# MoE scatter stage reworked: split-fp16 expert outputs with the gate folded into the PSUM evacuation, fp16 one-hot scatter matrix, new scaling, semaphores and SBUF layout

A Trainium2 kernel in raw Bass, reviewed for correctness before it was run.

## The reference

~~~python
import math
import jax, jax.numpy as jnp
from jax import lax
import numpy as np
D_MODEL = 1024
BATCH = 1
SEQ = 512
DEPTH = 1
N_META = 16
RET_HEADS = 4
RET_QK_HEAD = 128
RET_V_HEAD = 256
RET_CHUNK = 128
ROPE_BASE = 10000.0
HY_WIDTH = D_MODEL
HY_SHORT_CONV = 3
HY_EMB_DIM = 33
HY_FILTER_ORDER = 64
HY_FAST_DECAY_PCT = 0.3
HY_SLOW_DECAY_PCT = 1.5
HY_DECAY_TARGET = 1e-2
N_EXPERTS = 16
EC_CAPACITY = 2
D_FF_EXPERT = 2 * D_MODEL
RMS_EPS = 1e-6
RET_QK_W = RET_HEADS * RET_QK_HEAD
RET_V_W = RET_HEADS * RET_V_HEAD
IN_SPLITS = (RET_QK_W, RET_QK_W, RET_V_W, RET_V_W, 3 * HY_WIDTH, D_MODEL, D_MODEL)
IN_PROJ_W = sum(IN_SPLITS)
kernel_name = 'hybrid_retention_hyena_ecmoe_encoder'
def rms_norm(x, g):
    xf = x.astype(jnp.float32)
    y = xf * lax.rsqrt(jnp.mean(xf * xf, axis=-1, keepdims=True) + RMS_EPS)
    return (y * g.astype(jnp.float32)).astype(x.dtype)
def rotary(x, pos):
    half = x.shape[-1] // 2
    inv = ROPE_BASE ** (-jnp.arange(half, dtype=jnp.float32) / half)
    ang = pos[:, None] * inv[None, :]
    cos = jnp.cos(ang)[:, None, :].astype(x.dtype)
    sin = jnp.sin(ang)[:, None, :].astype(x.dtype)
    x1, x2 = x[..., :half], x[..., half:]
    return jnp.concatenate([x1 * cos - x2 * sin, x1 * sin + x2 * cos], axis=-1)
def bidir_retention(q, k, v, log_gf, log_gb):
    B, T, H, _ = q.shape
    dt = q.dtype
    C = RET_CHUNK
    pad = (-T) % C
    n = (T + pad) // C
    def to_chunks(a):
        a = jnp.pad(a, ((0, 0), (pad, 0), (0, 0), (0, 0)))
        return a.reshape(B, n, C, H, a.shape[-1]).transpose(0, 3, 1, 2, 4)
    qc, kc, vc = to_chunks(q), to_chunks(k), to_chunks(v)
    i = jnp.arange(C, dtype=jnp.float32)
    diff = i[:, None] - i[None, :]
    lf = log_gf[:, None, None]
    lb = log_gb[:, None, None]
    mask = jnp.exp(jnp.where(diff >= 0, lf * diff, -lb * diff)).astype(dt)
    scores = jnp.einsum('bhncd,bhned->bhnce', qc, kc) * mask[None, :, None]
    intra = jnp.einsum('bhnce,bhned->bhncd', scores, vc)
    w_end = jnp.exp(log_gf[:, None] * (C - 1 - i)[None, :]).astype(dt)
    w_start = jnp.exp(log_gb[:, None] * i[None, :]).astype(dt)
    a_f = jnp.einsum('bhncd,hc,bhnce->nbhde', kc, w_end, vc)
    a_b = jnp.einsum('bhncd,hc,bhnce->nbhde', kc, w_start, vc)
    dec_f = jnp.exp(log_gf * C).astype(dt)
    dec_b = jnp.exp(log_gb * C).astype(dt)
    def states(a, dec, reverse):
        def step(s, a_n):
            return s * dec[None, :, None, None] + a_n, s
        _, ss = lax.scan(step, jnp.zeros_like(a[0]), a, reverse=reverse)
        return ss
    s_f = states(a_f, dec_f, False)
    s_b = states(a_b, dec_b, True)
    qw_f = jnp.exp(log_gf[:, None] * (i + 1.0)[None, :]).astype(dt)
    qw_b = jnp.exp(log_gb[:, None] * (C - i)[None, :]).astype(dt)
    cross = (jnp.einsum('bhncd,hc,nbhde->bhnce', qc, qw_f, s_f)
             + jnp.einsum('bhncd,hc,nbhde->bhnce', qc, qw_b, s_b))
    o = (intra + cross).transpose(0, 2, 3, 1, 4).reshape(B, n * C, H, -1)
    return o[:, pad:]
def head_rms_norm(o, g):
    of = o.astype(jnp.float32)
    y = of * lax.rsqrt(jnp.mean(of * of, axis=-1, keepdims=True) + RMS_EPS)
    return (y * g.astype(jnp.float32).reshape(o.shape[2], o.shape[3])).astype(o.dtype)
def short_conv_centred(u, w, b):
    T = u.shape[1]
    half = HY_SHORT_CONV // 2
    up = jnp.pad(u, ((0, 0), (half, half), (0, 0)))
    return sum(up[:, j:j + T] * w[j] for j in range(HY_SHORT_CONV)) + b
def hyena_filters(T, w1, b1, w2, b2, w3, b3, freq, w4):
    f32 = jnp.float32
    t = jnp.arange(T, dtype=f32)
    t_norm = t / (T - 1)
    bands = (HY_EMB_DIM - 1) // 2
    fr = jnp.linspace(1e-4, bands - 1, bands, dtype=f32)
    ang = (2.0 * math.pi * t / T)[:, None] * fr[None, :]
    feat = jnp.concatenate([t_norm[:, None], jnp.cos(ang), -jnp.sin(ang)], axis=-1)
    fq = freq.astype(f32)
    hdn = jnp.sin(fq * (feat @ w1.astype(f32) + b1.astype(f32)))
    hdn = jnp.sin(fq * (hdn @ w2.astype(f32) + b2.astype(f32)))
    hdn = jnp.sin(fq * (hdn @ w3.astype(f32) + b3.astype(f32)))
    filt = (hdn @ w4.astype(f32)).reshape(T, 2, HY_WIDTH)
    max_decay = math.log(HY_DECAY_TARGET) / HY_FAST_DECAY_PCT
    min_decay = math.log(HY_DECAY_TARGET) / HY_SLOW_DECAY_PCT
    deltas = jnp.linspace(min_decay, max_decay, HY_WIDTH, dtype=f32)
    window = jnp.exp(-t_norm[:, None] * jnp.abs(deltas)[None, :])
    filt = filt * window[:, None, :]
    return filt[:, 0], filt[:, 1]
def bidir_fftconv(z, h_f, h_b):
    T = z.shape[1]
    n = 2 * T
    g = jnp.concatenate([h_f, jnp.zeros((1, h_f.shape[1]), jnp.float32), h_b[:0:-1]], axis=0)
    zf = jnp.fft.rfft(z.astype(jnp.float32), n=n, axis=1)
    gf = jnp.fft.rfft(g, n=n, axis=0)
    y = jnp.fft.irfft(zf * gf[None], n=n, axis=1)[:, :T]
    return y.astype(z.dtype)
def expert_choice_moe(xn, w_router, w_gate, w_up, w_down):
    B, T, _ = xn.shape
    cap = EC_CAPACITY * T // N_EXPERTS
    logits = jnp.einsum('btd,de->bte', xn, w_router).astype(jnp.float32)
    aff = jax.nn.softmax(logits, axis=-1)
    gate, idx = lax.top_k(jnp.swapaxes(aff, 1, 2), cap)
    bidx = jnp.arange(B)[:, None, None]
    xe = xn[bidx, idx]
    hid = jax.nn.silu(jnp.einsum('becd,edf->becf', xe, w_gate)) * jnp.einsum('becd,edf->becf', xe, w_up)
    ye = jnp.einsum('becf,efd->becd', hid, w_down) * gate[..., None].astype(xn.dtype)
    return jnp.zeros_like(xn).at[bidx, idx].add(ye)
def setup_inputs(seed: int = 0) -> dict:
    key = jax.random.key(seed)
    ks = iter(jax.random.split(key, 40))
    f32 = jnp.float32
    L = DEPTH
    def nrm(shape, scale):
        return jax.random.normal(next(ks), shape, f32) * scale
    hh = jnp.arange(RET_HEADS, dtype=f32)
    decay_base = jnp.log(2.0 ** (5.0 + hh) - 1.0)
    return {
        'x': nrm((BATCH, SEQ, D_MODEL), 1.0),
        'meta_tokens': nrm((N_META, D_MODEL), 1.0),
        'norm1_g': 1.0 + nrm((L, D_MODEL), 0.01),
        'w_in': nrm((L, D_MODEL, IN_PROJ_W), D_MODEL ** -0.5),
        'ret_decay_fwd': decay_base[None] + nrm((L, RET_HEADS), 0.1),
        'ret_decay_bwd': decay_base[None] + nrm((L, RET_HEADS), 0.1),
        'ret_head_norm_g': 1.0 + nrm((L, RET_V_W), 0.01),
        'w_ret_out': nrm((L, RET_V_W, D_MODEL), RET_V_W ** -0.5),
        'hy_conv_w': nrm((L, HY_SHORT_CONV, 3 * HY_WIDTH), HY_SHORT_CONV ** -0.5),
        'hy_conv_b': nrm((L, 3 * HY_WIDTH), 0.01),
        'hy_filt_w1': nrm((L, HY_EMB_DIM, HY_FILTER_ORDER), HY_EMB_DIM ** -0.5),
        'hy_filt_b1': nrm((L, HY_FILTER_ORDER), 0.01),
        'hy_filt_w2': nrm((L, HY_FILTER_ORDER, HY_FILTER_ORDER), HY_FILTER_ORDER ** -0.5),
        'hy_filt_b2': nrm((L, HY_FILTER_ORDER), 0.01),
        'hy_filt_w3': nrm((L, HY_FILTER_ORDER, HY_FILTER_ORDER), HY_FILTER_ORDER ** -0.5),
        'hy_filt_b3': nrm((L, HY_FILTER_ORDER), 0.01),
        'hy_filt_freq': 1.0 + nrm((L, HY_FILTER_ORDER), 0.01),
        'hy_filt_w4': nrm((L, HY_FILTER_ORDER, 2 * HY_WIDTH), 0.1 * HY_FILTER_ORDER ** -0.5),
        'hy_skip': nrm((L, HY_WIDTH), 1.0),
        'w_hy_out': nrm((L, HY_WIDTH, D_MODEL), HY_WIDTH ** -0.5),
        'w_o': nrm((L, D_MODEL, D_MODEL), D_MODEL ** -0.5),
        'norm2_g': 1.0 + nrm((L, D_MODEL), 0.01),
        'w_router': nrm((L, D_MODEL, N_EXPERTS), D_MODEL ** -0.5),
        'w_exp_gate': nrm((L, N_EXPERTS, D_MODEL, D_FF_EXPERT), D_MODEL ** -0.5),
        'w_exp_up': nrm((L, N_EXPERTS, D_MODEL, D_FF_EXPERT), D_MODEL ** -0.5),
        'w_exp_down': nrm((L, N_EXPERTS, D_FF_EXPERT, D_MODEL), D_FF_EXPERT ** -0.5),
        'final_norm_g': 1.0 + nrm((D_MODEL,), 0.01),
    }
def reference(x, meta_tokens, norm1_g, w_in, ret_decay_fwd, ret_decay_bwd, ret_head_norm_g, w_ret_out,
              hy_conv_w, hy_conv_b, hy_filt_w1, hy_filt_b1, hy_filt_w2, hy_filt_b2, hy_filt_w3, hy_filt_b3,
              hy_filt_freq, hy_filt_w4, hy_skip, w_hy_out, w_o, norm2_g, w_router, w_exp_gate, w_exp_up,
              w_exp_down, final_norm_g):
    B = x.shape[0]
    meta = jnp.broadcast_to(meta_tokens[None].astype(x.dtype), (B, N_META, D_MODEL))
    h = jnp.concatenate([meta, x], axis=1)
    T = h.shape[1]
    pos = jnp.arange(T, dtype=jnp.float32)
    offs = np.cumsum(IN_SPLITS)[:-1].tolist()
    for l in range(DEPTH):
        xn = rms_norm(h, norm1_g[l])
        proj = xn @ w_in[l]
        q, k, v, g_ret, u_hy, gate_a, gate_b = jnp.split(proj, offs, axis=-1)
        q = rotary(q.reshape(B, T, RET_HEADS, RET_QK_HEAD), pos)
        k = rotary(k.reshape(B, T, RET_HEADS, RET_QK_HEAD), pos) * (RET_QK_HEAD ** -0.5)
        v = v.reshape(B, T, RET_HEADS, RET_V_HEAD)
        o = bidir_retention(q, k, v,
                            jax.nn.log_sigmoid(ret_decay_fwd[l].astype(jnp.float32)),
                            jax.nn.log_sigmoid(ret_decay_bwd[l].astype(jnp.float32)))
        o = head_rms_norm(o, ret_head_norm_g[l]).reshape(B, T, RET_V_W)
        y_a = (jax.nn.silu(g_ret) * o) @ w_ret_out[l]
        uc = short_conv_centred(u_hy, hy_conv_w[l], hy_conv_b[l])
        x0, x1, vh = jnp.split(uc, 3, axis=-1)
        h_f, h_b = hyena_filters(T, hy_filt_w1[l], hy_filt_b1[l], hy_filt_w2[l], hy_filt_b2[l],
                                 hy_filt_w3[l], hy_filt_b3[l], hy_filt_freq[l], hy_filt_w4[l])
        z = x1 * vh
        y_b = (x0 * (bidir_fftconv(z, h_f, h_b) + z * hy_skip[l])) @ w_hy_out[l]
        mixed = jax.nn.sigmoid(gate_a) * y_a + jax.nn.sigmoid(gate_b) * y_b
        h = h + mixed @ w_o[l]
        h = h + expert_choice_moe(rms_norm(h, norm2_g[l]), w_router[l], w_exp_gate[l],
                                  w_exp_up[l], w_exp_down[l])
    return rms_norm(h, final_norm_g)[:, N_META:]
_drawn_inputs = setup_inputs
def setup_inputs(seed=0):
    import zlib
    import numpy as np
    out = dict(_drawn_inputs(seed))
    spreads = {}
    factors = {'norm1_g': 4.359,
     'ret_head_norm_g': 64.0,
     'hy_conv_b': 5.168,
     'hy_filt_b1': 8.0,
     'hy_filt_b2': 8.0,
     'hy_filt_b3': 8.0,
     'hy_filt_freq': 8.0,
     'norm2_g': 40.832,
     'final_norm_g': 31.413}
    for name, (base, spread) in spreads.items():
        noise = np.random.default_rng([zlib.crc32(name.encode()), seed]).standard_normal(out[name].shape)
        drawn = base * np.exp(spread * noise) if base else spread * noise
        out[name] = __import__('jax').numpy.asarray(drawn.astype(out[name].dtype))
    for name, factor in factors.items():
        out[name] = (out[name] * factor).astype(out[name].dtype)
    return out
~~~

## The kernel before

This version passed the check below.

Parts that the change does not touch are left out, as marked.

~~~python
from contextlib import ExitStack
import concourse.bass as bass
from concourse import mybir
F32 = mybir.dt.float32
F16 = mybir.dt.float16
BF16 = mybir.dt.bfloat16
U32 = mybir.dt.uint32
ALU = mybir.AluOpType
ACT = mybir.ActivationFunctionType
AX_X = mybir.AxisListType.X
D, SEQ, NMETA, HEADS, DK, DV = 1024, 512, 16, 4, 128, 256
T = SEQ + NMETA
E, FF = 16, 2048
CAP = 2 * T // E
ROUNDS = -(-CAP // 8)
EPS = 1e-6
KD = D // 128
TS = [(0, NMETA)] + [(NMETA + 128 * i, 128) for i in range(SEQ // 128)]
NT = len(TS)
CUT = TS[3][0]
P0 = 512 - CUT
CW = 256
HALF = 512
UW = TS[-1][0] + T
U0 = TS[-1][0]
W_S = 2.0 ** 8
Z_S = 2.0 ** -2
F_S = 2.0 ** 6
G_S = 2.0 ** -8
YA_S = 2.0 ** -4
YB_S = 2.0 ** -6
MIX_S = 2.0 ** -4
HID_S = 2.0 ** -6
MAGIC = 1.5 * 2.0 ** 23
TWO_PI = 6.283185307179586
PI_HI = 6.28125
PI_LO = TWO_PI - PI_HI
PI_IN = 3.1415925
C_G1, C_RG, C_CW, C_CB, C_SK, C_DF, C_DB, C_WR, N_PAR = 0, 8, 16, 88, 112, 120, 124, 128, 256
C_TOK, C_EPS, N_CON = 0, 5, 8
F_W1, F_W2, F_W3, F_B, F_FQ, N_FP = 0, 64, 128, 192, 195, 196
def chunk_list():
    out = []
    for hf in range(2):
        for part in (1, 2, 0):
            out += [("w_in", 3072 + D * part + HALF * hf + CW * c) for c in range(2)]
# ... lines 47 to 55 left out
CHUNKS = chunk_list()
NCH = len(CHUNKS)
C_Q, C_V, C_GR, C_A, C_B, C_O = 12, 16, 20, 24, 32, 40
AHEAD = 3
MOE_CH = 12
SLOTS = 6
def job_list():
# ... lines 63 to 108 left out
    for c in range(4):
        for i in range(2):
            add(("GB", 2 * c + i), "gate_ready", KD + 2 * c + i + 1)
        for i in range(2):
            add(("YB", 2 * c + i), "mix_b", 2 * c + i + 1)
    for c in range(4):
        for k in range(NT):
            add(("WO", c, k), "h_add", c * NT + k + 1)
    for j in range(KD):
        add(("XT", j), "xt_evac", j + 1)
    add(("L",), "logits_in", 2)
    add(("AT",), "work_in", 1)
    add(("C",), "cols_in", 1)
    for i in range(2):
        add(("R", i), "idx_row", i + 1)
    return jobs
JOBS = job_list()
AT = {name: n for n, (name, _, _) in enumerate(JOBS)}
NJ = len(JOBS)
LAST_JOB = []
for _n in range(NCH):
    if _n < C_Q:
        _hf, _r = divmod(_n, 6)
        _part, _c = divmod(_r, 2)
        LAST_JOB.append(AT[("U", _hf, _part, 2 * _c + 1)])
# ... lines 134 to 142 left out
        LAST_JOB.append(AT[(("YA" if _n < C_B else "YB") if _o else _g, 2 * _c + 1)])
    else:
        LAST_JOB.append(AT[("WO", _n - C_O, NT - 1)])
SEMS = ("consts filt_params dft_fwd dft_inv win tables rows2 h_tok h_again g_rows moe_consts out_stored "
        "rms1_sq rms1_root rms1_inv hs_ready x_hi x_split border conv_w "
        "raw_hi raw_lo tile_done filt_arg filt_red sin_ready "
        "u_evac u_step u_used filt_win filt_sum filt_hi filt_lo g_evac z_ready zt_hi zt_split "
        "z_skip z_mul p_sum p_hi p_lo y_done yb_prod yb_hi yb_split "
        "dec_exp dec_ln dec_neg mask_arg mask_ready rot_mul rot_a rot_ready v_evac sc_ready sq_ready rms_root rms_inv "
        "silu_ready og_ready yain_prod yain_hi yain_split gate_ready mix_a mix_b mix_sum mix_hi mix_split h_add "
        "rms2_sq rms2_root rms2_inv xn2_ready xt_evac lg_zero logits_in lg_sub lg_exp lg_aff work_in "
        "idx_found xn2_hi xn2_lo cols_in blk_ready idx_row sel_ready xe_done chain w_scaled w_split xcur_hi xcur_lo "
        "chunk_used st_ready silu_g hid_ready hidt_done hidt_hi hidt_lo ye_ready scat_done moe_add "
        "fin_sq fin_root fin_inv fin_ready").split()
def build(nc, A, out):
    ctx = ExitStack()
    with ctx:
        base = (nc.sbuf_base + 63) // 64 * 64
        SM, XN, YA, YB = 0, 4096, 4096 + 21120, 4096 + 2 * 21120
        RAW = YB + 16896
        SPL = RAW + 24576
        TOP = SPL + 24576
        END = TOP + SLOTS * 16384
        ctx.enter_context(nc.sbuf_tensor("arena", [128, (END + base - nc.sbuf_base) // 4 + 8], F32))
        def sb(name, shape, dt, off):
            return nc.alloc_sbuf_tensor_at(name, shape, dt, offset=base + off)
        S = {n: ctx.enter_context(nc.semaphore("s_" + n)) for n in SEMS}
        raw_in = [ctx.enter_context(nc.semaphore(f"s_raw_in{i}")) for i in range(3)]
        slot_in = [ctx.enter_context(nc.semaphore(f"s_slot_in{i}")) for i in range(SLOTS)]
        ps_all = ctx.enter_context(nc.psum_tensor("ps_all", [128, 4096], F32))
# ... lines 173 to 184 left out
        lsum = sb("lsum", [128, NT], F32, SM + 2784)
        vals = sb("vals", [E, 8 * ROUNDS], F32, SM + 2816)
        idxu = sb("idxu", [E, 8 * ROUNDS], U32, SM + 3104)
        idxf = sb("idxf", [E, 8 * ROUNDS], F32, SM + 3392)
        cols = sb("cols", [CAP, 2 * E], F32, SM + 3904)
        xnt = sb("xnt", [128, KD, 2, T], F16, XN)
        xn2 = sb("xn2", [128, NT, D], F32, XN)
        dft_f = sb("dft_f", [128, NT, 4, T], F16, YA)
        yain = sb("yain", [128, KD, 2, T], F16, YA)
        h = sb("h", [128, NT, D], F32, YA)
        ybin = sb("ybin", [128, KD, 2, T], F16, YB)
        xn2t = sb("xn2t", [128, KD, T], F32, YB)
        st = sb("st", [CAP, SEQ], F32, YB)
        ye = sb("ye", [CAP, D], F32, YB + 2048)
        junk2 = sb("junk2", [128, D], F32, YB + 2048 + 4096)
        hidt = sb("hidt", [128, 2, 16, CAP], F16, YB + 2048 + 8192)
        xcur = sb("xcur", [128, 2, KD, CAP], F16, XN)
        sel = sb("sel", [128, NT, CAP], F16, XN + 3072)
        hid = sb("hid", [CAP, FF], F32, XN + 4096)
        hg = sb("hg", [CAP, FF], F32, XN + 4096 + 8192)
        raw = [sb(f"raw{i}", [128, KD, CW], F32, RAW + 8192 * i) for i in range(3)]
        wsp = [sb(f"wsp{i}", [128, 2, KD, CW], F16, SPL + 8192 * i) for i in range(3)]
        g2b = sb("g2b", [128, D], F32, RAW)
        gfb = sb("gfb", [128, D], F32, RAW + 4096)
        iota = sb("iota", [128, T], F32, RAW + 8192)
        idxb = sb("idxb", [128, E * CAP], F32, RAW + 10304)
# ... lines 211 to 250 left out
        tb = [sb(f"tb{i}", [128, T], F32, TOP + 86656 + 2112 * i) for i in range(2)]
        def pair(n, a=0, b=1024, p=128):
            q = n % 4
            return ps_all[0:p, 1024 * q + a:1024 * q + b]
# ... lines 255 to 272 left out
        def _(sp):
            sp.dma_start(htok[0:NMETA, 0, :], A["meta_tokens"]).then_inc(S["h_tok"], 16)
            sp.dma_start(htok[:, 1:NT, :], A["x"][0].rearrange("(k p) d -> p k d", p=128)).then_inc(S["h_tok"], 16)
            def load_chunk(n):
# ... lines 277 to 282 left out
            for n in range(NCH):
# ... lines 284 to 301 left out
                if n == C_B + 2:
                    sp.wait_ge(S["tile_done"], AT[("YA", KD - 1)] + 1)
                    sp.dma_start(h[0:NMETA, 0, :], A["meta_tokens"]).then_inc(S["h_again"], 16)
                    sp.dma_start(h[:, 1:NT, :], A["x"][0].rearrange("(k p) d -> p k d", p=128)).then_inc(S["h_again"], 16)
            sp.wait_ge(S["raw_lo"], NCH)
            sp.dma_start(g2b[:, :], A["norm2_g"][0].partition_broadcast(128)).then_inc(S["g_rows"], 16)
            sp.dma_start(gfb[:, :], A["final_norm_g"].partition_broadcast(128)).then_inc(S["g_rows"], 16)
            sp.dma_start(iota[:, :], A["c_iota"]).then_inc(S["moe_consts"], 16)
            sp.dma_start(blk[:, :], A["c_blk"]).then_inc(S["moe_consts"], 16)
            sp.wait_ge(S["tile_done"], AT[("WO", 3, NT - 1)] + 1)
            load_first(4)
            load_first(5)
            def load(e, c, used):
                if c != 8:
                    sp.wait_ge(S["chunk_used"], used + 1 if c == 7 else used)
                sp.dma_start(moe_dst(c), moe_src(e, c)).then_inc(slot_in[c % SLOTS], 16)
            with sp.Fori(0, E - 1) as e:
# ... lines 319 to 329 left out
        def _(pool):
            nc.gpsimd.memset(ones[:, :], 1.0).then_inc(S["border"], 1)
            for hf in range(2):
                for k in range(NT):
# ... lines 334 to 339 left out
                    nc.gpsimd.tensor_tensor(tmp[2][0:p, :], tmp[0][0:p, :], tmp[1][0:p, :], ALU.add).then_inc(S["filt_sum"], 1)
                    nc.gpsimd.tensor_tensor(tmp[3][0:p, :], tmp[0][0:p, :], tmp[1][0:p, :], ALU.subtract).then_inc(S["filt_sum"], 1)
                    for i, dst in enumerate((fp_, fm_)):
                        pool.wait_ge(S["filt_hi"], 2 * n + i + 1)
# ... lines 344 to 364 left out
        def _(act):
# ... lines 366 to 392 left out
            def u_evac(u):
# ... lines 394 to 398 left out
                if u >= 2:
                    act.wait_ge(S["u_used"], u - 1)
                nc.scalar.activation(upad[u % 2][:, 1:T + 1], full(j), ACT.Copy, scale=1.0 / W_S).then_inc(S["u_evac"], 1)
                nc.scalar.activation(acc[u % 2][:, :], full(j), ACT.Identity, scale=cw[:, ct:ct + 1],
                                     bias=par[:, C_CB + ct:C_CB + ct + 1]).then_inc(S["u_evac"], 1)
            for j in range(KD):
                act.wait_ge(S["tile_done"], AT[("X", j)] + 1)
                nc.scalar.activation(xnt[:, j, 0, :], full(AT[("X", j)]), ACT.Copy,
                                     scale=par[:, C_G1 + j:C_G1 + j + 1]).then_inc(S["x_hi"], 1)
                if j == 1:
                    sine(0)
            act.wait_ge(S["conv_w"], 1)
            act.wait_ge(S["border"], 5)
            for hf in range(2):
                for part in range(3):
                    for c in range(2):
                        raw_hi(6 * hf + 2 * part + c + 2)
                        for i in (2 * c, 2 * c + 1):
                            u_evac(12 * hf + 4 * part + i)
                            if part == 2:
                                n = 4 * hf + i
                                act.wait_ge(S["yb_prod"], n + 1)
                                nc.scalar.activation(ybin[:, n, 0, :], acc[(12 * hf + 8 + i) % 2][:, :], ACT.Copy).then_inc(S["yb_hi"], 1)
                        if hf == 0 and part == 0:
                            sine(c + 1)
                    if part == 0:
                        for k in range(NT):
                            p, n = TS[k][1], hf * NT + k
                            for i, dst in enumerate((fp_, fm_)):
                                act.wait_ge(S["filt_sum"], 2 * n + i + 1)
                                nc.scalar.activation(dst[0:p, k, 0, :], tmp[2 + i][0:p, :], ACT.Copy).then_inc(S["filt_hi"], 1)
                    if part == 1:
                        for f in range(NT):
                            p, j = TS[f][1], AT[("G", hf, f)]
                            act.wait_ge(S["tile_done"], j + 1)
                            nc.scalar.activation(gsp[0:p, f, :, :].rearrange("p a n -> p (a n)"), pair(j, p=p), ACT.Copy,
                                                 scale=G_S).then_inc(S["g_evac"], 1)
                        for k in range(NT):
                            p, j = TS[k][1], AT[("ZT", hf, k)]
                            act.wait_ge(S["tile_done"], j + 1)
                            nc.scalar.activation(zt_t[0:p, k, 0, :], pair(j, 0, HALF, p), ACT.Copy, scale=Z_S).then_inc(S["zt_hi"], 1)
                        for f in range(NT):
                            p, n = TS[f][1], hf * NT + f
                            for i in range(2):
                                act.wait_ge(S["p_sum"], 2 * n + i + 1)
                                nc.scalar.activation(psp[0:p, f, 2 * i, :], tmp[2 * i][0:p, :], ACT.Copy).then_inc(S["p_hi"], 1)
            raw_hi(C_Q + 2)
            nc.scalar.activation(dec[:, 0:8], par[:, C_DF:C_DF + 8], ACT.Exp, scale=-1.0).then_inc(S["dec_exp"], 1)
            act.wait_ge(S["dec_exp"], 1)
            nc.scalar.activation(dec[:, 8:16], dec[:, 0:8], ACT.Ln, bias=ones[:, 0:1]).then_inc(S["dec_ln"], 1)
# ... lines 449 to 453 left out
            for c in range(4):
                raw_hi(C_V + 2 + c)
                for k in range(NT):
                    p, j = TS[k][1], AT[("V", c, k)]
                    act.wait_ge(S["tile_done"], j + 1)
                    nc.scalar.activation(v[0:p, k, CW * c:CW * c + CW], pair(j, 0, CW, p), ACT.Copy, scale=1.0 / W_S).then_inc(S["v_evac"], 1)
            for hh in range(HEADS):
                for j2 in range(2):
                    j = AT[("O", hh, j2)]
                    act.wait_ge(S["tile_done"], j + 1)
                    if hh:
                        act.wait_ge(S["tile_done"], AT[("N", hh - 1)] + 1)
                    nc.scalar.activation(qk[:, hh + 4 * j2, :], full(j), ACT.Copy).then_inc(S["sq_ready"], 1)
                    nc.scalar.activation(sqb[:, j2, :], full(j), ACT.Square).then_inc(S["sq_ready"], 1)
                j = AT[("N", hh)]
                act.wait_ge(S["tile_done"], j + 1)
                nc.scalar.activation(rs[:, hh, :], full(j), ACT.Sqrt, scale=1.0 / DV, bias=eps).then_inc(S["rms_root"], 1)
            for c in range(4):
                raw_hi(C_GR + 2 + c)
                for j in (2 * c, 2 * c + 1):
                    act.wait_ge(S["tile_done"], AT[("GR", j)] + 1)
                    if j >= 2:
                        act.wait_ge(S["yain_prod"], j - 1)
                    nc.scalar.activation(sgt[j % 2][:, :], full(AT[("GR", j)]), ACT.Silu, scale=1.0 / W_S).then_inc(S["silu_ready"], 1)
                    act.wait_ge(S["yain_prod"], j + 1)
                    nc.scalar.activation(yain[:, j, 0, :], tb[j % 2][:, :], ACT.Copy).then_inc(S["yain_hi"], 1)
            for c in range(4):
                raw_hi(C_A + 2 + 2 * c)
                for j in (2 * c, 2 * c + 1):
                    act.wait_ge(S["tile_done"], AT[("GA", j)] + 1)
                    if j >= 2:
                        act.wait_ge(S["mix_a"], j - 1)
                    nc.scalar.activation(sgt[j % 2][:, :], full(AT[("GA", j)]), ACT.Sigmoid, scale=1.0 / W_S).then_inc(S["gate_ready"], 1)
                raw_hi(C_A + 3 + 2 * c)
            for c in range(4):
                raw_hi(C_B + 2 + 2 * c)
                for j in (2 * c, 2 * c + 1):
# ... lines 491 to 493 left out
                    else:
                        act.wait_ge(S["mix_a"], KD)
                    nc.scalar.activation(sgt[j % 2][:, :], full(AT[("GB", j)]), ACT.Sigmoid, scale=1.0 / W_S).then_inc(S["gate_ready"], 1)
                raw_hi(C_B + 3 + 2 * c)
                for j in (2 * c, 2 * c + 1):
                    act.wait_ge(S["mix_sum"], j + 1)
                    nc.scalar.activation(mixp[:, j, 0, :], tb[j % 2][:, :], ACT.Copy).then_inc(S["mix_hi"], 1)
            raw_hi(C_O + 2)
            raw_hi(C_O + 3)
            for k, (_, p) in enumerate(TS):
# ... lines 504 to 507 left out
                act.wait_ge(S["rms2_sq"], k + 1)
                nc.scalar.activation(root[0:p, k:k + 1], ss[0:p, k:k + 1], ACT.Sqrt, bias=eps[0:p, :], scale=1.0 / D).then_inc(S["rms2_root"], 1)
            for k, (_, p) in enumerate(TS):
                act.wait_ge(S["xn2_ready"], k + 1)
                if k == 0:
                    act.wait_ge(S["tile_done"], AT[("WO", 3, NT - 1)] + 1)
                nc.scalar.activation(xn2p[0:p, k, 0, :], xn2[0:p, k, :], ACT.Copy).then_inc(S["xn2_hi"], 1)
            for j in range(KD):
                act.wait_ge(S["tile_done"], AT[("XT", j)] + 1)
                nc.scalar.activation(xn2t[:, j, :], full(AT[("XT", j)]), ACT.Copy).then_inc(S["xt_evac"], 1)
            act.wait_ge(S["lg_sub"], 1)
            nc.scalar.activation(lgs[:, :, :], lgs[:, :, :], ACT.Exp).then_inc(S["lg_exp"], 1)
            def evac_x(e):
                act.wait_ge(S["xe_done"], e + 1)
                for b in range(2):
                    src = ps_all[:, 512 * b:512 * b + 4 * CAP].rearrange("p (k c) -> p k c", k=4)
                    nc.scalar.activation(xcur[:, 0, 4 * b:4 * b + 4, :], src, ACT.Copy).then_inc(S["xcur_hi"], 1)
            def scale(e, c):
                act.wait_ge(slot_in[c % SLOTS], e * 32 + 16 * (c // SLOTS + 1))
                nc.scalar.activation(slot[c % SLOTS][:, :], slot[c % SLOTS][:, :], ACT.Copy, scale=W_S).then_inc(S["w_scaled"], 1)
            act.wait_ge(S["xn2_lo"], NT)
            evac_x(0)
            for c in range(AHEAD):
                scale(0, c)
            def moe(e, last):
                for c in range(AHEAD, 7):
                    scale(e, c)
                act.wait_ge(S["chunk_used"], e * MOE_CH + 4)
                nc.scalar.activation(hg[:, :], ps_all[0:CAP, 0:FF], ACT.Silu, scale=1.0 / W_S).then_inc(S["silu_g"], 1)
                for c in range(7, 10):
                    scale(e, c)
                if not last:
                    act.wait_ge(S["chunk_used"], e * MOE_CH + 8)
                    evac_x(e + 1)
                for b in range(3):
                    t0, t1 = 7 * b, min(16, 7 * b + 7)
                    act.wait_ge(S["hidt_done"], e * 3 + b + 1)
                    nc.scalar.activation(hidt[:, 0, t0:t1, :].rearrange("p t c -> p (t c)"),
                                         ps_all[:, 1024 + 512 * b:1024 + 512 * b + CAP * (t1 - t0)], ACT.Copy, scale=HID_S).then_inc(S["hidt_hi"], 1)
                scale(e, 10)
                scale(e, 11)
                if not last:
                    scale(e + 1, 0)
                act.wait_ge(S["chunk_used"], e * MOE_CH + 12)
                nc.scalar.activation(ye[:, :], ps_all[0:CAP, 2560:3584], ACT.Copy, scale=1.0 / (W_S * HID_S)).then_inc(S["ye_ready"], 1)
                if not last:
                    for c in range(1, AHEAD):
                        scale(e + 1, c)
            with act.Fori(0, E - 1) as e:
                moe(e, False)
            moe(E - 1, True)
            for k in range(1, NT):
                act.wait_ge(S["moe_add"], (E - 1) * 4 + k)
                if k > 1:
                    act.wait_ge(S["fin_sq"], k - 1)
                nc.scalar.activation(junk2[:, :], h[:, k, :], ACT.Square, accum_out=ss[:, k:k + 1]).then_inc(S["fin_sq"], 1)
                act.wait_ge(S["fin_sq"], k)
                nc.scalar.activation(root[:, k:k + 1], ss[:, k:k + 1], ACT.Sqrt, bias=eps, scale=1.0 / D).then_inc(S["fin_root"], 1)
        @block.vector
        def _(dve):
# ... lines 568 to 572 left out
            def raw_lo(n):
# ... lines 574 to 576 left out
                nc.vector.scalar_tensor_tensor(wsp[n % 3][:, 1, :, :], raw[n % 3][:, :, :], W_S, wsp[n % 3][:, 0, :, :],
                                               ALU.mult, ALU.subtract).then_inc(S["raw_lo"], 1)
            for i in range(2):
                nc.vector.memset(upad[i][:, 0:1], 0.0).then_inc(S["border"], 1)
                nc.vector.memset(upad[i][:, T + 1:T + 2], 0.0).then_inc(S["border"], 1)
            dve.wait_ge(S["consts"], 48)
            nc.vector.tensor_scalar(cw[:, :], par[:, C_CW + 24:C_CW + 48], 1.0 / W_S, None, ALU.mult).then_inc(S["conv_w"], 1)
            link(nc.vector.tensor_scalar(rgs[:, :], par[:, C_RG:C_RG + 8], YA_S, None, ALU.mult))
            dve.wait_ge(S["rms1_root"], 2)
            link(nc.vector.reciprocal(rinv[:, 1:NT], root[:, 1:NT]))
            link(nc.vector.reciprocal(rinv[0:NMETA, 0:1], root[0:NMETA, 0:1]))
            for k, (_, p) in enumerate(TS):
                nc.vector.tensor_scalar(htok[0:p, k, :], htok[0:p, k, :], rinv[0:p, k:k + 1], None, ALU.mult).then_inc(S["hs_ready"], 1)
            def filt_arg(l):
                j = AT[("H", l)]
# ... lines 592 to 605 left out
            for j in range(KD):
# ... lines 607 to 609 left out
                nc.vector.scalar_tensor_tensor(xnt[:, j, 1, :], full(AT[("X", j)]), par[:, C_G1 + j:C_G1 + j + 1],
                                               xnt[:, j, 0, :], ALU.mult, ALU.subtract).then_inc(S["x_split"], 1)
                if j < 2:
                    raw_lo(j)
            def conv(u):
# ... lines 615 to 628 left out
                else:
# ... lines 630 to 632 left out
                    dve.wait_ge(S["yb_hi"], n + 1)
                    nc.vector.tensor_tensor(ybin[:, n, 1, :], ac[:, :], ybin[:, n, 0, :], ALU.subtract).then_inc(S["u_used"], 1)
            for hf in range(2):
                for part in range(3):
# ... lines 637 to 642 left out
                    if part == 0:
# ... lines 644 to 646 left out
                        for k in range(NT):
# ... lines 648 to 657 left out
                            else:
                                nc.vector.tensor_tensor(tmp[1][0:p, :], pair(j, 512, 1024, p), win[0:p, k, :], ALU.mult).then_inc(S["filt_win"], 1)
                    if part == 1:
                        for k in range(NT):
                            p, n, j = TS[k][1], hf * NT + k, AT[("ZT", hf, k)]
                            dve.wait_ge(S["zt_hi"], n + 1)
                            nc.vector.scalar_tensor_tensor(zt_t[0:p, k, 1, :], pair(j, 0, HALF, p), Z_S, zt_t[0:p, k, 0, :],
                                                           ALU.mult, ALU.subtract).then_inc(S["zt_split"], 1)
                        dve.wait_ge(S["filt_lo"], 2 * NT * (hf + 1))
                        dve.wait_ge(S["filt_hi"], 2 * NT * (hf + 1))
# ... lines 668 to 732 left out
            for c in range(4):
                raw_lo(C_GR + 2 + c)
                for j in (2 * c, 2 * c + 1):
# ... lines 736 to 739 left out
                    dve.wait_ge(S["yain_hi"], j + 1)
                    nc.vector.tensor_tensor(yain[:, j, 1, :], tb[j % 2][:, :], yain[:, j, 0, :], ALU.subtract).then_inc(S["yain_split"], 1)
            for c in range(4):
                raw_lo(C_A + 2 + 2 * c)
# ... lines 744 to 749 left out
            for c in range(4):
                raw_lo(C_B + 2 + 2 * c)
                raw_lo(C_B + 3 + 2 * c)
                for j in (2 * c, 2 * c + 1):
                    dve.wait_ge(S["tile_done"], AT[("YB", j)] + 1)
                    dve.wait_ge(S["gate_ready"], KD + j + 1)
                    if j >= 2:
# ... lines 757 to 761 left out
                    dve.wait_ge(S["mix_hi"], j + 1)
                    nc.vector.tensor_tensor(mixp[:, j, 1, :], tb[j % 2][:, :], mixp[:, j, 0, :], ALU.subtract).then_inc(S["mix_split"], 1)
            raw_lo(C_O + 2)
            dve.wait_ge(S["h_again"], 32)
            for c in range(4):
                if c == 1:
                    raw_lo(C_O + 3)
                for k, (_, p) in enumerate(TS):
                    j = AT[("WO", c, k)]
                    hc = h[0:p, k, CW * c:CW * c + CW]
                    dve.wait_ge(S["tile_done"], j + 1)
                    nc.vector.scalar_tensor_tensor(hc, pair(j, 0, CW, p), 1.0 / (W_S * MIX_S), hc, ALU.mult, ALU.add).then_inc(S["h_add"], 1)
            dve.wait_ge(S["g_rows"], 32)
            for k, (_, p) in enumerate(TS):
# ... lines 776 to 780 left out
            for k, (_, p) in enumerate(TS):
                dve.wait_ge(S["xn2_hi"], k + 1)
                nc.vector.tensor_tensor(xn2p[0:p, k, 1, :], xn2[0:p, k, :], xn2p[0:p, k, 0, :], ALU.subtract).then_inc(S["xn2_lo"], 1)
            link(nc.vector.memset(lgs[:, 0, :], 0.0))
            j = AT[("L",)]
            dve.wait_ge(S["tile_done"], j + 1)
            nc.vector.tensor_copy(lgs[:, 1:NT, :].rearrange("p k e -> p (k e)"), pair(j, E, NT * E)).then_inc(S["logits_in"], 1)
            nc.vector.tensor_copy(lgs[0:NMETA, 0, :], pair(j, 0, E, NMETA)).then_inc(S["logits_in"], 1)
            dve.wait_ge(S["logits_in"], 2)
            link(nc.vector.tensor_reduce(lmax[:, :], lgs[:, :, :], AX_X, ALU.max))
            nc.vector.tensor_tensor(lgs[:, :, :], lgs[:, :, :], lmax[:, :].unsqueeze(2).to_broadcast([128, NT, E]),
                                    ALU.subtract).then_inc(S["lg_sub"], 1)
            dve.wait_ge(S["lg_exp"], 1)
            link(nc.vector.tensor_reduce(lsum[:, :], lgs[:, :, :], AX_X, ALU.add))
# ... lines 795 to 803 left out
                link(nc.vector.max(v8, work[:, :]))
                link(nc.vector.max_index(i8, v8, work[:, :]))
                if r < ROUNDS - 1:
                    link(nc.vector.match_replace(work[:, :], v8, work[:, :], -1.0))
            nc.vector.tensor_copy(idxf[:, :], idxu[:, :]).then_inc(S["idx_found"], 1)
            dve.wait_ge(S["idx_found"], 1)
            dve.wait_ge(S["moe_consts"], 32)
            nc.vector.tensor_tensor(blki[:, :, :], idxf[:, 0:CAP].unsqueeze(1).to_broadcast([E, E, CAP]),
                                    blk[:, :].rearrange("p (e c) -> p e c", e=E), ALU.mult).then_inc(S["blk_ready"], 1)
            dve.wait_ge(S["xt_evac"], KD)
            j = AT[("C",)]
            dve.wait_ge(S["tile_done"], j + 1)
            nc.vector.tensor_copy(cols[:, :], pair(j, 0, 2 * E, CAP)).then_inc(S["cols_in"], 1)
            for i in range(2):
                j = AT[("R", i)]
                dve.wait_ge(S["tile_done"], j + 1)
                nc.vector.tensor_copy(idxb[:, T * i:T * i + T], full(j)).then_inc(S["idx_row"], 1)
            dve.wait_ge(S["cols_in"], 1)
            dve.wait_ge(S["idx_row"], 2)
            def select(e):
                for k, (_, p) in enumerate(TS):
                    nc.vector.tensor_scalar(sel[0:p, k, :], idxb[0:p, bass.ds(e * CAP, CAP)], con[0:p, C_TOK + k:C_TOK + k + 1], None,
                                            ALU.is_equal).then_inc(S["sel_ready"], 1)
            select(0)
            def split_x(e):
                for b in range(2):
                    dve.wait_ge(S["xcur_hi"], e * 2 + b + 1)
                    src = ps_all[:, 512 * b:512 * b + 4 * CAP].rearrange("p (k c) -> p k c", k=4)
                    nc.vector.tensor_tensor(xcur[:, 1, 4 * b:4 * b + 4, :], src, xcur[:, 0, 4 * b:4 * b + 4, :], ALU.subtract).then_inc(S["xcur_lo"], 1)
            def split_w(e, c):
                i = c % SLOTS
                dve.wait_ge(S["w_scaled"], e * MOE_CH + c + 1)
                nc.vector.tensor_tensor(slot_lo[i], slot[i][:, :], slot_hi[i], ALU.subtract).then_inc(S["w_split"], 1)
            split_x(0)
            for c in range(AHEAD):
                split_w(0, c)
            def moe(e, last):
                nc.vector.tensor_scalar(st[:, :], iota[0:CAP, NMETA:T], cols[:, bass.ds(e, 1)], cols[:, bass.ds(e + E, 1)],
                                        ALU.is_equal, ALU.mult).then_inc(S["st_ready"], 1)
                if not last:
                    dve.wait_ge(S["xe_done"], e + 1)
                    select(e + 1)
                for c in range(AHEAD, 10):
                    split_w(e, c)
                dve.wait_ge(S["silu_g"], e + 1)
                dve.wait_ge(S["chunk_used"], e * MOE_CH + 8)
                for b in range(2):
                    w0, w1 = 1024 * b, 1024 * b + 1024
                    nc.vector.scalar_tensor_tensor(hid[:, w0:w1], ps_all[0:CAP, 2048 + w0:2048 + w1], 1.0 / W_S, hg[:, w0:w1],
                                                   ALU.mult, ALU.mult).then_inc(S["hid_ready"], 1)
                if not last:
                    split_x(e + 1)
                for b in range(3):
                    t0, t1 = 7 * b, min(16, 7 * b + 7)
                    dve.wait_ge(S["hidt_hi"], e * 3 + b + 1)
                    nc.vector.scalar_tensor_tensor(hidt[:, 1, t0:t1, :].rearrange("p t c -> p (t c)"),
                                                   ps_all[:, 1024 + 512 * b:1024 + 512 * b + CAP * (t1 - t0)], HID_S,
                                                   hidt[:, 0, t0:t1, :].rearrange("p t c -> p (t c)"), ALU.mult, ALU.subtract).then_inc(S["hidt_lo"], 1)
                split_w(e, 10)
                split_w(e, 11)
                if not last:
                    split_w(e + 1, 0)
                for k in range(1, NT):
                    dve.wait_ge(S["scat_done"], e * 4 + k)
                    b = (1024, 0)[k % 2]
                    nc.vector.tensor_tensor(h[:, k, :], ps_all[:, b:b + D], h[:, k, :], ALU.add).then_inc(S["moe_add"], 1)
                if not last:
                    for c in range(1, AHEAD):
                        split_w(e + 1, c)
            with dve.Fori(0, E - 1) as e:
                moe(e, False)
            moe(E - 1, True)
            for k in range(1, NT):
                dve.wait_ge(S["fin_root"], k)
                link(nc.vector.reciprocal(rinv[:, k:k + 1], root[:, k:k + 1]))
                dve.wait_ge(S["fin_sq"], k)
                nc.vector.scalar_tensor_tensor(h[:, k, :], h[:, k, :], rinv[:, k:k + 1], gfb[:, :], ALU.mult, ALU.mult).then_inc(S["fin_ready"], 1)
        @block.tensor
        def _(pe):
# ... lines 883 to 888 left out
            def end(ins):
                ins.then_inc(S["tile_done"], 1)
            def wide(n, p, terms, before=lambda i: None):
                for i, (l, r) in enumerate(terms):
                    before(i)
# ... lines 894 to 1096 left out
                nc.tensor.matmul(dst, l[0], hi, start=first, stop=False)
                nc.tensor.matmul(dst, l[0], lo, start=False, stop=False)
                return nc.tensor.matmul(dst, l[1], hi, start=False, stop=last)
            def moe(e, last_one):
                later = not isinstance(e, int) or e
                pe.wait_ge(S["xcur_lo"], e * 2 + 2)
                pe.wait_ge(S["xcur_hi"], e * 2 + 2)
                if later:
                    pe.wait_ge(S["moe_add"], e * 4)
                for c in range(MOE_CH):
                    i = c % SLOTS
                    if c == 4 and later:
                        pe.wait_ge(S["ye_ready"], e)
                    if c == 8:
                        if not last_one:
                            pe.wait_ge(S["silu_g"], e + 1)
                            gather(e + 1)
                        for b in range(3):
                            if b < 2:
                                pe.wait_ge(S["silu_g"], e + 1)
                                if b == 0:
                                    pe.wait_ge(S["hid_ready"], e * 2 + 1)
                                else:
                                    pe.wait_ge(S["hid_ready"], e * 2 + 2)
                            for t in range(7 * b, min(16, 7 * b + 7)):
                                j, s = divmod(t, 4)
                                dst = 1024 + 512 * b + CAP * (t - 7 * b)
                                last = nc.tensor.transpose(ps_all[:, dst:dst + CAP], hid[:, 512 * j + s:512 * j + s + 4 * 127 + 1:4], ident[0:CAP, 0:CAP])
                            last.then_inc(S["hidt_done"], 1)
                    pe.wait_ge(S["w_split"], e * MOE_CH + c + 1)
                    if c in (8, 9, 11):
                        b = {8: 1, 9: 2, 11: 3}[c]
                        pe.wait_ge(S["hidt_hi"], e * 3 + b)
                        pe.wait_ge(S["hidt_lo"], e * 3 + b)
                    if c < 8:
                        for kk in range(2):
                            k = 2 * (c % 4) + kk
                            l = [xcur[:, q, k, :] for q in range(2)]
                            for j in range(4):
                                b = 2048 * (c // 4) + 512 * j
                                last = three_w(ps_all[0:CAP, b:b + 512], l, FF * kk + 512 * j, 512, i, k == 0, k == KD - 1)
                    else:
                        for s in range(4):
                            t = 4 * (c - 8) + s
                            l = [hidt[:, q, t, :] for q in range(2)]
                            for n in range(2):
                                last = three_w(ps_all[0:CAP, 2560 + 512 * n:3072 + 512 * n], l, D * s + 512 * n, 512, i, t == 0, t == 15)
                    last.then_inc(S["chunk_used"], 1)
                pe.wait_ge(S["ye_ready"], e + 1)
                pe.wait_ge(S["st_ready"], e + 1)
                if not last_one:
                    pe.wait_ge(S["xcur_lo"], e * 2 + 4)
                for k in range(1, NT):
                    b = (1024, 0)[k % 2]
                    if k > 2:
                        pe.wait_ge(S["moe_add"], e * 4 + k - 2)
                    for n in range(2):
                        last = nc.tensor.matmul(ps_all[:, b + 512 * n:b + 512 * n + 512], st[:, 128 * (k - 1):128 * k],
                                                ye[:, 512 * n:512 * n + 512], start=True, stop=True)
                    last.then_inc(S["scat_done"], 1)
            moe(0, False)
            with pe.Fori(1, E - 1) as e:
                moe(e, False)
            moe(E - 1, True)
def shape_tables():
    import numpy as np
    f32 = np.float32
    def tiles(a):
        o = np.zeros((128, NT) + a.shape[1:], a.dtype)
        for k, (s0, p) in enumerate(TS):
            o[:p, k] = a[s0:s0 + p]
# ... lines 1168 to 1203 left out
def kernel(**inputs):
# ... lines 1205 to 1228 left out
    for n, x in arrays.items():
        x = np.ascontiguousarray(x)
        feeds[f"in_{n}"] = x
        aps[n] = nc.dram_tensor(f"in_{n}", x.shape, mb.dt.from_np(x.dtype), kind="ExternalInput").ap()
    out = nc.dram_tensor("out", (1, SEQ, D), F32, kind="ExternalOutput").ap()
# ... lines 1234 to 1237 left out
~~~

## The change

The change takes the expert scatter matmuls off fp32. The gate, together with the descaling and a new factor `YE_S`, is folded into `cols[:, E:2E]` and applied by ScalarE while it evacuates the expert output. That evacuation produces an fp32 copy `yeg` and an fp16 high half, and VectorE forms the fp16 low half. The scatter matrix `st` becomes a pure fp16 one-hot, each scatter tile accumulates a high and a low matmul, and the add into `h` removes `YE_S`.

~~~diff
--- before.py
+++ after.py
@@ -30,8 +30,9 @@
 YA_S = 2.0 ** -4
 YB_S = 2.0 ** -6
 MIX_S = 2.0 ** -4
 HID_S = 2.0 ** -6
+YE_S = 2.0 ** -4
 MAGIC = 1.5 * 2.0 ** 23
 TWO_PI = 6.283185307179586
 PI_HI = 6.28125
 PI_LO = TWO_PI - PI_HI
@@ -117,9 +118,9 @@
     for j in range(KD):
         add(("XT", j), "xt_evac", j + 1)
     add(("L",), "logits_in", 2)
     add(("AT",), "work_in", 1)
-    add(("C",), "cols_in", 1)
+    add(("C",), "cols_in", 2)
     for i in range(2):
         add(("R", i), "idx_row", i + 1)
     return jobs
 JOBS = job_list()
@@ -151,9 +152,9 @@
         "dec_exp dec_ln dec_neg mask_arg mask_ready rot_mul rot_a rot_ready v_evac sc_ready sq_ready rms_root rms_inv "
         "silu_ready og_ready yain_prod yain_hi yain_split gate_ready mix_a mix_b mix_sum mix_hi mix_split h_add "
         "rms2_sq rms2_root rms2_inv xn2_ready xt_evac lg_zero logits_in lg_sub lg_exp lg_aff work_in "
         "idx_found xn2_hi xn2_lo cols_in blk_ready idx_row sel_ready xe_done chain w_scaled w_split xcur_hi xcur_lo "
-        "chunk_used st_ready silu_g hid_ready hidt_done hidt_hi hidt_lo ye_ready scat_done moe_add "
+        "chunk_used st_ready silu_g hid_ready hidt_done hidt_hi hidt_lo ye_ready ye_lo scat_done moe_add "
         "fin_sq fin_root fin_inv fin_ready").split()
 def build(nc, A, out):
     ctx = ExitStack()
     with ctx:
@@ -193,10 +194,11 @@
         yain = sb("yain", [128, KD, 2, T], F16, YA)
         h = sb("h", [128, NT, D], F32, YA)
         ybin = sb("ybin", [128, KD, 2, T], F16, YB)
         xn2t = sb("xn2t", [128, KD, T], F32, YB)
-        st = sb("st", [CAP, SEQ], F32, YB)
-        ye = sb("ye", [CAP, D], F32, YB + 2048)
+        st = sb("st", [CAP, SEQ], F16, YB)
+        yeg = sb("yeg", [CAP, D], F32, YB + 2048)
+        ye = sb("ye", [CAP, 2, D], F16, YB + 2048 + 4096)
         junk2 = sb("junk2", [128, D], F32, YB + 2048 + 4096)
         hidt = sb("hidt", [128, 2, 16, CAP], F16, YB + 2048 + 8192)
         xcur = sb("xcur", [128, 2, KD, CAP], F16, XN)
         sel = sb("sel", [128, NT, CAP], F16, XN + 3072)
@@ -526,8 +528,9 @@
                 act.wait_ge(slot_in[c % SLOTS], e * 32 + 16 * (c // SLOTS + 1))
                 nc.scalar.activation(slot[c % SLOTS][:, :], slot[c % SLOTS][:, :], ACT.Copy, scale=W_S).then_inc(S["w_scaled"], 1)
             act.wait_ge(S["xn2_lo"], NT)
             evac_x(0)
+            act.wait_ge(S["cols_in"], 2)
             for c in range(AHEAD):
                 scale(0, c)
             def moe(e, last):
                 for c in range(AHEAD, 7):
@@ -548,9 +551,10 @@
                 scale(e, 11)
                 if not last:
                     scale(e + 1, 0)
                 act.wait_ge(S["chunk_used"], e * MOE_CH + 12)
-                nc.scalar.activation(ye[:, :], ps_all[0:CAP, 2560:3584], ACT.Copy, scale=1.0 / (W_S * HID_S)).then_inc(S["ye_ready"], 1)
+                nc.scalar.activation(yeg[:, :], ps_all[0:CAP, 2560:3584], ACT.Copy, scale=cols[:, bass.ds(e + E, 1)]).then_inc(S["ye_ready"], 1)
+                nc.scalar.activation(ye[:, 0, :], ps_all[0:CAP, 2560:3584], ACT.Copy, scale=cols[:, bass.ds(e + E, 1)]).then_inc(S["ye_ready"], 1)
                 if not last:
                     for c in range(1, AHEAD):
                         scale(e + 1, c)
             with act.Fori(0, E - 1) as e:
@@ -812,14 +816,15 @@
                                     blk[:, :].rearrange("p (e c) -> p e c", e=E), ALU.mult).then_inc(S["blk_ready"], 1)
             dve.wait_ge(S["xt_evac"], KD)
             j = AT[("C",)]
             dve.wait_ge(S["tile_done"], j + 1)
-            nc.vector.tensor_copy(cols[:, :], pair(j, 0, 2 * E, CAP)).then_inc(S["cols_in"], 1)
+            nc.vector.tensor_copy(cols[:, 0:E], pair(j, 0, E, CAP)).then_inc(S["cols_in"], 1)
+            nc.vector.tensor_scalar(cols[:, E:2 * E], pair(j, E, 2 * E, CAP), YE_S / (W_S * HID_S), None, ALU.mult).then_inc(S["cols_in"], 1)
             for i in range(2):
                 j = AT[("R", i)]
                 dve.wait_ge(S["tile_done"], j + 1)
                 nc.vector.tensor_copy(idxb[:, T * i:T * i + T], full(j)).then_inc(S["idx_row"], 1)
-            dve.wait_ge(S["cols_in"], 1)
+            dve.wait_ge(S["cols_in"], 2)
             dve.wait_ge(S["idx_row"], 2)
             def select(e):
                 for k, (_, p) in enumerate(TS):
                     nc.vector.tensor_scalar(sel[0:p, k, :], idxb[0:p, bass.ds(e * CAP, CAP)], con[0:p, C_TOK + k:C_TOK + k + 1], None,
@@ -837,10 +842,10 @@
             split_x(0)
             for c in range(AHEAD):
                 split_w(0, c)
             def moe(e, last):
-                nc.vector.tensor_scalar(st[:, :], iota[0:CAP, NMETA:T], cols[:, bass.ds(e, 1)], cols[:, bass.ds(e + E, 1)],
-                                        ALU.is_equal, ALU.mult).then_inc(S["st_ready"], 1)
+                nc.vector.tensor_scalar(st[:, :], iota[0:CAP, NMETA:T], cols[:, bass.ds(e, 1)], None,
+                                        ALU.is_equal).then_inc(S["st_ready"], 1)
                 if not last:
                     dve.wait_ge(S["xe_done"], e + 1)
                     select(e + 1)
                 for c in range(AHEAD, 10):
@@ -860,14 +865,16 @@
                                                    ps_all[:, 1024 + 512 * b:1024 + 512 * b + CAP * (t1 - t0)], HID_S,
                                                    hidt[:, 0, t0:t1, :].rearrange("p t c -> p (t c)"), ALU.mult, ALU.subtract).then_inc(S["hidt_lo"], 1)
                 split_w(e, 10)
                 split_w(e, 11)
+                dve.wait_ge(S["ye_ready"], e * 2 + 2)
+                nc.vector.tensor_tensor(ye[:, 1, :], yeg[:, :], ye[:, 0, :], ALU.subtract).then_inc(S["ye_lo"], 1)
                 if not last:
                     split_w(e + 1, 0)
                 for k in range(1, NT):
                     dve.wait_ge(S["scat_done"], e * 4 + k)
                     b = (1024, 0)[k % 2]
-                    nc.vector.tensor_tensor(h[:, k, :], ps_all[:, b:b + D], h[:, k, :], ALU.add).then_inc(S["moe_add"], 1)
+                    nc.vector.scalar_tensor_tensor(h[:, k, :], ps_all[:, b:b + D], 1.0 / YE_S, h[:, k, :], ALU.mult, ALU.add).then_inc(S["moe_add"], 1)
                 if not last:
                     for c in range(1, AHEAD):
                         split_w(e + 1, c)
             with dve.Fori(0, E - 1) as e:
@@ -1105,9 +1112,9 @@
                     pe.wait_ge(S["moe_add"], e * 4)
                 for c in range(MOE_CH):
                     i = c % SLOTS
                     if c == 4 and later:
-                        pe.wait_ge(S["ye_ready"], e)
+                        pe.wait_ge(S["ye_ready"], e * 2)
                     if c == 8:
                         if not last_one:
                             pe.wait_ge(S["silu_g"], e + 1)
                             gather(e + 1)
@@ -1141,19 +1148,21 @@
                             l = [hidt[:, q, t, :] for q in range(2)]
                             for n in range(2):
                                 last = three_w(ps_all[0:CAP, 2560 + 512 * n:3072 + 512 * n], l, D * s + 512 * n, 512, i, t == 0, t == 15)
                     last.then_inc(S["chunk_used"], 1)
-                pe.wait_ge(S["ye_ready"], e + 1)
+                pe.wait_ge(S["ye_ready"], e * 2 + 2)
+                pe.wait_ge(S["ye_lo"], e + 1)
                 pe.wait_ge(S["st_ready"], e + 1)
                 if not last_one:
                     pe.wait_ge(S["xcur_lo"], e * 2 + 4)
                 for k in range(1, NT):
                     b = (1024, 0)[k % 2]
                     if k > 2:
                         pe.wait_ge(S["moe_add"], e * 4 + k - 2)
                     for n in range(2):
-                        last = nc.tensor.matmul(ps_all[:, b + 512 * n:b + 512 * n + 512], st[:, 128 * (k - 1):128 * k],
-                                                ye[:, 512 * n:512 * n + 512], start=True, stop=True)
+                        for q in range(2):
+                            last = nc.tensor.matmul(ps_all[:, b + 512 * n:b + 512 * n + 512], st[:, 128 * (k - 1):128 * k],
+                                                    ye[:, q, 512 * n:512 * n + 512], start=q == 0, stop=q == 1)
                     last.then_inc(S["scat_done"], 1)
             moe(0, False)
             with pe.Fori(1, E - 1) as e:
                 moe(e, False)
~~~

## The check

The check is the build for the chip, then a run in the instruction-level simulator with its race detector on. The run must end, and the outputs must be finite and agree with the reference within bounds. The ways it can end:

A. it passes
B. a data race: two accesses to the same memory (SBUF, PSUM or DRAM) that nothing orders, a PSUM bank conflict among them
C. a semaphore race: a wait that different increments can meet, or an increment or clear that is not ordered with a wait and can change what the wait sees
D. deadlock or hang: instructions wait on each other for ever, whether the build finds the cycle, the simulator stops, or the run times out
E. NaN or inf turns up in an output or on the way
F. wrong values: finite, but they differ from the reference by more than the check allows
G. a read of memory that was never written or still holds another tile's data, or an access out of bounds
H. the build refuses the kernel: no space, an operand or instruction that the hardware rules do not allow, or a check of the builder such as low-precision accumulation
I. the chip stops the program with an error

## The review, before the run

**SBUF layout (least trusted).** With offsets relative to YB:
- `st` now takes 1024 bytes from 0.
- `yeg` is 2048..6144, the old place of `ye`.
- `ye` is `[CAP, 2, D]` F16, 4096 bytes at `YB + 2048 + 4096`, so 6144..10240.
- `hidt` starts at 10240, so it is clear.
- `junk2` is still `sb("junk2", [128, D], F32, YB + 2048 + 4096)`, also 6144..10240.

So `ye` and `junk2` are the same bytes on partitions 0..65. Before the change, `ye` ended where `junk2` began.

`junk2` is written by ScalarE in the final norm. At k=1 the only gate is `act.wait_ge(S["moe_add"], (E - 1) * 4 + k)`, which is 61. Its chain is: PE scatter k=1 of expert 15, `scat_done` 61, VectorE add, `moe_add` 61, then the ScalarE Square into `junk2`.

PE still has scatter tiles k=2, 3 and 4 of expert 15 to run, and each reads `ye[:, q, ...]`:
- k=2 has no `moe_add` wait, and nothing tells ScalarE that it is finished.
- k=3 waits `e * 4 + k - 2` = 61, the very value that releases ScalarE, so the two start together.
- k=4 waits 62 and reads after or during the overwrite.

ScalarE's last ordering with PE is `chunk_used` and the `scat_done` behind `moe_add` 61. Neither covers PE's later reads. The final loop is not touched by the change. This is an unordered write against reads. On a chip, fp32 squares read as fp16 could put wrong values or NaN patterns into the last scatter tiles.

**`ye` and `yeg` within the expert loop.** ScalarE writes both after `chunk_used` e*12+12. PE issues those chunks after the scatter of e-1, and completes in order, so the old reads are done. PE passed `ye_lo` ≥ e before that scatter, so VectorE's old read of `yeg` is done too. VectorE writes `ye[:, 1, :]` after all four `scat_done` of e-1. Safe.

**`ye_ready` counts.** Two increments per expert. VectorE and PE wait e*2+2, and PE at c == 4 waits e*2, which covers both ScalarE reads of columns 2560:3584 before they are overwritten. `ye_lo` has one increment per expert against e+1. Safe.

**Deadlock.** VectorE's new wait stands after `split_w(e, 11)`. PE can therefore finish chunk 11, ScalarE can evacuate, and only then does VectorE go on. ScalarE's `scale(e + 1, 0)` does not need VectorE's later `split_w(e + 1, 0)`. Safe.

**`cols_in`.** VectorE increments it twice. The job release and VectorE's wait both became 2, and ScalarE gained a wait for 2 before it uses `cols` as a scale. `evac_x(0)` already needs a gather whose `select(0)` follows that point, so there is no cycle.

**`st`.** It is rewritten at the top of each expert, after VectorE has waited for all four scatters of the previous one. Zero and one are exact in fp16.

**PSUM.** Each 512-column scatter output is one bank, opened with `start=q == 0` and closed with `stop=q == 1`, with no interleaving inside the bank. The k=3 and k=4 reuse of columns is still held by `moe_add`.

**Numerics.** The scale is 2^-4 / (2^8 · 2^-6) = 2^-6, and `1.0 / YE_S` restores it. Expert outputs of order 10^3, peaking at several thousand, become hundreds, inside fp16. High plus low keeps about 22 bits. Both halves come from the same PSUM values and scale.

**Build.** Pointer scales on `ACT.Copy` already appear in the `x_hi` evacuation. A register-indexed `cols` pointer was already used on VectorE. Both matmul operands are fp16. The small remaining doubt is the dynamic pointer on ScalarE.

Chances: A 4%, B 85%, C 1%, D 1%, E 3%, F 3%, G 1%, H 2%, I 0%.

Forecast: B

## The result

The version failed with a data race.

~~~text
RaceCondition: Single-core race (core 0)
WRITE(junk2_76) without proper synchronization with prior op READ(ye_75) which is PE instruction #12218, but this WRITE is only synchronized with PE instructions through #12217.
Prior Instruction I-10198 :  PE Matmult out=[dt.float32@ps_all_set+1024:[[4096, 128], [1, 512]]] in=[dt.float16@ye_75_set:[[2048, 66], [1, 512]], dt.float16@st_73_set+128:[[512, 66], [1, 128]]] start_tensor_calc=True stop_tensor_calc=False tile_size=(128, 128) tile_position=(0, 0) 
Current Instruction I-1376 : ACT Activation wait:S[s_moe_add]>=61 out=[dt.float32@junk2_76_set:[[1024, 128], [1, 1024]], dt.float32@ss_54_set+1:[[8, 128], [1, 1]]] in=[dt.float32@h_70_set+1024:[[5120, 128], [1, 1024]], 0, 1, 0] func=ActivationFunctionType.Square  update:S[s_fin_sq]++1
  F
~~~

## The repair

A later version passed the same check. Against the failing version:

~~~diff
--- before.py
+++ after.py
@@ -198,18 +198,19 @@
         st = sb("st", [CAP, SEQ], F16, YB)
         yeg = sb("yeg", [CAP, D], F32, YB + 2048)
         ye = sb("ye", [CAP, 2, D], F16, YB + 2048 + 4096)
         junk2 = sb("junk2", [128, D], F32, YB + 2048 + 4096)
         hidt = sb("hidt", [128, 2, 16, CAP], F16, YB + 2048 + 8192)
         xcur = sb("xcur", [128, 2, KD, CAP], F16, XN)
         sel = sb("sel", [128, NT, CAP], F16, XN + 3072)
         hid = sb("hid", [CAP, FF], F32, XN + 4096)
         hg = sb("hg", [CAP, FF], F32, XN + 4096 + 8192)
+        junk3 = sb("junk3", [128, D], F32, XN + 4096 + 8192)
         raw = [sb(f"raw{i}", [128, KD, CW], F32, RAW + 8192 * i) for i in range(3)]
         wsp = [sb(f"wsp{i}", [128, 2, KD, CW], F16, SPL + 8192 * i) for i in range(3)]
         g2b = sb("g2b", [128, D], F32, RAW)
         gfb = sb("gfb", [128, D], F32, RAW + 4096)
         iota = sb("iota", [128, T], F32, RAW + 8192)
         idxb = sb("idxb", [128, E * CAP], F32, RAW + 10304)
         blk = sb("blk", [E, E * CAP], F32, RAW + 14528)
         blki = sb("blki", [E, E, CAP], F32, RAW + 18752)
         xn2p = sb("xn2p", [128, NT, 2, D], F16, SPL)
@@ -558,19 +559,19 @@
                     for c in range(1, AHEAD):
                         scale(e + 1, c)
             with act.Fori(0, E - 1) as e:
                 moe(e, False)
             moe(E - 1, True)
             for k in range(1, NT):
                 act.wait_ge(S["moe_add"], (E - 1) * 4 + k)
                 if k > 1:
                     act.wait_ge(S["fin_sq"], k - 1)
-                nc.scalar.activation(junk2[:, :], h[:, k, :], ACT.Square, accum_out=ss[:, k:k + 1]).then_inc(S["fin_sq"], 1)
+                nc.scalar.activation(junk3[:, :], h[:, k, :], ACT.Square, accum_out=ss[:, k:k + 1]).then_inc(S["fin_sq"], 1)
                 act.wait_ge(S["fin_sq"], k)
                 nc.scalar.activation(root[:, k:k + 1], ss[:, k:k + 1], ACT.Sqrt, bias=eps, scale=1.0 / D).then_inc(S["fin_root"], 1)
         @block.vector
         def _(dve):
             chain = [0]
             def link(ins):
                 chain[0] += 1
                 ins.then_inc(S["chain"], 1)
                 dve.wait_ge(S["chain"], chain[0])
~~~

## Which parts matter

Each of these was run through the same check:

- only the part of the repair at lines 207 to 207 (from `raw = [sb(f"raw{i}", [128, KD, CW], F32, RAW + 8192 * i) for i in rang`) of the failing version: failed with a data race, as before

## Why

**The fault.** The change moved `ye` onto bytes that already belonged to the final norm's scratch buffer. The two lines stand next to each other:

`ye = sb("ye", [CAP, 2, D], F16, YB + 2048 + 4096)`
`junk2 = sb("junk2", [128, D], F32, YB + 2048 + 4096)`

Each takes 4096 bytes per partition from the same offset, so they coincide on partitions 0 to 65. Before the change, `ye` was `[CAP, D]` F32 at `YB + 2048` and ended exactly where `junk2` begins. That old range now holds `yeg`.

ScalarE writes `junk2` in the final loop, and its gate is `act.wait_ge(S["moe_add"], (E - 1) * 4 + k)`. With E = 16 and k = 1 that is 61, the value in the tool message. The message's `ss_54_set+1` and `h_70_set+1024` also fit k = 1.

**Order of events in `moe(E - 1, True)`:**
1. PE runs scatter tile k = 1, and its last matmul increments `scat_done`.
2. VectorE waits for that, adds tile 1 into `h`, and raises `moe_add` to 61.
3. ScalarE passes its wait and starts the Square into `junk2`.
4. Nothing has shown ScalarE that PE's tiles 2, 3 and 4 are finished, and all of them read `ye`.

The named read matches tile 2. It reads `st_73_set+128`, which is `128 * (k - 1)` at k = 2. It writes `ps_all_set+1024`, which is `b` for an even k with n = 0. Its `stop_tensor_calc=False` is q = 0.

Tile 2 has no `moe_add` wait, because `if k > 2` skips it, so it follows tile 1 directly in PE's stream. The message says ScalarE is ordered only through PE instruction #12217 and the read is #12218. That fits #12217 being the last matmul of tile 1.

Tiles 3 and 4 have the same defect. Tile 3 waits for 61, the value that releases ScalarE, and tile 4 waits for 62. No wait on ScalarE before the first Square covers either one. The message reports only the first conflict.

**The repair.** It has two lines. One defines `junk3` at `XN + 4096 + 8192`, and the other makes the Square write `junk3` instead of `junk2`. The definition alone was run and failed with a data race as before, as expected of a line that changes no access. The cure is therefore the changed output of the Square. The definition only supplies the name it needs. The Square line alone was not run and would refer to an undefined name.

This removes the conflict and does not merely silence the detector. The new place is the first half of `hg`. ScalarE writes `hg` itself. VectorE's last read of it is the product into `hid` in expert 15, which comes before VectorE's add that raises `moe_add` to 61, so the existing wait covers that read. In the shown code PE reads `hid`, which ends where `hg` begins, and never `hg`. On the partitions from `CAP` up the bytes belonged to `xn2`, whose shown readers precede the expert loop.

**Other repairs.** A ScalarE wait on `scat_done` for all four tiles of expert 15 before the final loop should also order the two, at the cost of overlap (not run).

**Not settled.** No run shows what values the failing version would have produced. Other uses of `junk2` may stand in the omitted lines. The repaired version keeps that buffer and passes.

## On a chip

Yes, it can do harm: the page "Trainium Architecture — The Big Picture" says engines run in parallel and that unsynchronised access to the same memory is a real hazard. By the code, tile 3 starts on the same `moe_add` value that releases the Square and tile 4 on the next one, so expert 15's last scatter tiles could multiply fp32 squares read as fp16 and add the result into `h`. How often this would happen is not run.

## The review in hindsight

The review was right in cause, place and letter. The deciding step was to compute byte ranges and include an alias that the diff does not touch: "`junk2` is still `sb("junk2", [128, D], F32, YB + 2048 + 4096)`, also 6144..10240". It then evaluated ScalarE's gate as 61 and asked which PE reads remain after that value. It singled out k=2 as having no `moe_add` wait, which is the read the tool named.

One statement is too strong: "k=4 waits 62 and reads after or during the overwrite". Nothing makes ScalarE start by then, so k=4 could also read before it. The access is unordered either way, and the forecast does not depend on it.

## What to carry to other kernels

When a change moves or resizes a buffer in a hand-placed arena, compute the byte range of every buffer in that region, including those the diff leaves alone. For each new overlap, find each engine's last access to one buffer and the first writer of the other, and evaluate the separating waits with real numbers, also at the end of the last loop trip. A semaphore that shows one tile is finished says nothing about later tiles that still read the same operand. Here the wait for 61 covered only the first of four scatter tiles.
